# A change to a kernel

A Trainium2 kernel in raw Bass. Each change is traced through the code before it is run; then its result is given, and at the end why.

## The inputs

From the reference program:

~~~python
D_MODEL = 2048
BATCH = 1
SEQ = 256
DEPTH = 1
N_META = 16
D_ATTN = D_MODEL // 2
N_HEADS_SB = 16
HEAD_DIM_SB = D_ATTN // N_HEADS_SB
D_POOL = D_MODEL // 4
POOL_WINDOWS = (2, 4, 8, 16)
N_POOL_GROUPS = len(POOL_WINDOWS)
POOL_GROUP_DIM = D_POOL // N_POOL_GROUPS
D_CONV = D_MODEL // 4
CONV_WIDTH = 31
D_MIX = D_ATTN + D_POOL + D_CONV
D_IN_PROJ = 3 * D_ATTN + D_POOL + 2 * D_CONV
D_FF = ((8 * D_MODEL + 3 * 256 - 1) // (3 * 256)) * 256
BLOCK_Q = 128
EPS = 1e-6
kernel_name = "hybrid_stickbreak_pool_conformer_trunk"
_drawn_inputs = setup_inputs
def setup_inputs(seed: int = 0) -> dict:
    key = jax.random.key(seed)
    ks = jax.random.split(key, 20)
    f32 = jnp.float32
    def nrm(k, shape, scale):
        return jax.random.normal(k, shape, f32) * scale
    def gain(k, shape):
        return 1.0 + 0.05 * jax.random.normal(k, shape, f32)
    return {
        "x": nrm(ks[0], (BATCH, SEQ, D_MODEL), 1.0),
        "meta_tokens": nrm(ks[1], (N_META, D_MODEL), 1.0),
        "pre_mix_g": gain(ks[2], (DEPTH, D_MODEL)),
        "w_in": nrm(ks[3], (DEPTH, D_MODEL, D_IN_PROJ), D_MODEL ** -0.5),
        "w_pool": nrm(ks[4], (DEPTH, N_POOL_GROUPS, POOL_GROUP_DIM, POOL_GROUP_DIM), POOL_GROUP_DIM ** -0.5),
        "pool_scale": gain(ks[5], (DEPTH, D_POOL)),
        "w_dw": nrm(ks[6], (DEPTH, CONV_WIDTH, D_CONV), CONV_WIDTH ** -0.5),
        "b_dw": nrm(ks[7], (DEPTH, D_CONV), 0.02),
        "conv_ln_g": gain(ks[8], (DEPTH, D_CONV)),
        "conv_ln_b": nrm(ks[9], (DEPTH, D_CONV), 0.02),
        "w_pw": nrm(ks[10], (DEPTH, D_CONV, D_CONV), D_CONV ** -0.5),
        "mix_out_g": gain(ks[11], (DEPTH, D_MIX)),
        "w_out": nrm(ks[12], (DEPTH, D_MIX, D_MODEL), D_MIX ** -0.5),
        "post_mix_g": gain(ks[13], (DEPTH, D_MODEL)),
        "pre_ffn_g": gain(ks[14], (DEPTH, D_MODEL)),
        "w_gate": nrm(ks[15], (DEPTH, D_MODEL, D_FF), D_MODEL ** -0.5),
        "w_up": nrm(ks[16], (DEPTH, D_MODEL, D_FF), D_MODEL ** -0.5),
        "w_down": nrm(ks[17], (DEPTH, D_FF, D_MODEL), D_FF ** -0.5),
        "post_ffn_g": gain(ks[18], (DEPTH, D_MODEL)),
    }
def setup_inputs(seed=0):
    import zlib
    import numpy as np
    out = dict(_drawn_inputs(seed))
    spreads = {}
    factors = {'pool_scale': 2.684, 'b_dw': 3.513, 'conv_ln_b': 7.02}
    for name, (base, spread) in spreads.items():
        noise = np.random.default_rng([zlib.crc32(name.encode()), seed]).standard_normal(out[name].shape)
        drawn = base * np.exp(spread * noise) if base else spread * noise
        out[name] = __import__('jax').numpy.asarray(drawn.astype(out[name].dtype))
    for name, factor in factors.items():
        out[name] = (out[name] * factor).astype(out[name].dtype)
    return out
~~~

## The kernel

This version passes the check below. Parts that the changes do not touch are left out, as marked.

~~~python
from contextlib import ExitStack
import concourse.bass as bass
from concourse import mybir
F32 = mybir.dt.float32
F32R = mybir.dt.float32r
ALU = mybir.AluOpType
ACT = mybir.ActivationFunctionType
AX = mybir.AxisListType
P = 128
EPS = 1e-6
NEG = -1e30
WSLOTS = 4
CK = 4
BLK = 256
DCOLS = 512
LAG = 3
WARM_LOAD, WARM_ROWS, WARM_PARTS, WARM_FFN = 26, 10, 4, 30
def build_trunk(nc, x, meta, pre_mix_g, w_in, w_pool, pool_scale, w_dw, b_dw, conv_ln_g, conv_ln_b, w_pw,
                mix_out_g, w_out, post_mix_g, pre_ffn_g, w_gate, w_up, w_down, post_ffn_g, out):
    _, SEQ, D = x.shape
    META = meta.shape[0]
    TOK = META + SEQ
    NQ = SEQ // P
    KT = D // P
    TAPS, DC = w_dw.shape[1], w_dw.shape[2]
    NPG, PG = w_pool.shape[1], w_pool.shape[2]
    DP = NPG * PG
    DA = D - DP - DC
    DH = 64
    FF = w_gate.shape[2]
    FT = FF // P
# ... lines 32 to 34 left out
    GROUPS = DA // BLK
    HPG = BLK // DH
# ... lines 37 to 39 left out
    Q_ATT = Q_POOL + 2 * CK
    PER_G = 3 * CK
    Q_OUT = Q_ATT + GROUPS * PER_G
# ... lines 43 to 61 stand in the diff
    POOL_AT = Q_POOL + 2 * CK + LAG + 1
    TAP_ORDER = [(w, t) for pair in range(CT // 2) for w in range(TAPS) for t in (2 * pair, 2 * pair + 1)]
    TAPS_AT, n_taps = {}, 0
    for q in range(TAP_FROM, SC + PER_G + 2):
# ... lines 66 to 89 left out
    with ExitStack() as ctx:
# ... lines 91 to 97 left out
        CE = CK * BLK
        raw = sb_at("raw", [P, WSLOTS, CE], F32, place(4 * WSLOTS * CE))
        w_hi = sb_at("w_hi", [P, WSLOTS, CE], F32R, place(4 * WSLOTS * CE))
        w_lo = sb_at("w_lo", [P, WSLOTS, CE], F32R, place(4 * WSLOTS * CE))
        a_in = place(4 * KT * 2 * TOK)
        u = sb_at("u", [P, KT, 2, TOK], F32R, a_in)
        f_acc = sb_at("f_acc", [P, NQ, D], F32, a_in)
        a_xt = place(4 * KT * SEQ)
        xT = sb_at("xT", [P, KT, SEQ], F32, a_xt)
        gbc = sb_at("gbc", [P, D], F32, a_xt)
        tmp_ffn = sb_at("tmp_ffn", [P, 4, 2 * SEQ], F32, a_xt + 4 * D)
# ... lines 109 to 111 left out
        h2rows = sb_at("h2rows", [P, NQ, D], F32, a_y)
        side = sb_at("side", [P, KT * SEQ], F32, a_y)
        a_c = place(4 * 1152)
        cst = sb_at("cst", [P, 1152], F32, a_c)
        a_ff = place(4 * FT * 2 * SEQ)
        ffn = sb_at("ffn", [P, FT, 2, SEQ], F32R, a_ff)
        AR = (FT - KT) * 2 * SEQ
        arena = sb_at("arena", [P, AR], F32, a_ff + 4 * KT * 2 * SEQ)
        assert top[0] <= nc.sbuf_usable_end
        def carve(tensor, at, *dims):
            n = 1
            for d in dims:
                n *= d
            ap = tensor[:, at:at + n]
            if len(dims) == 2:
                ap = ap.rearrange("p (a b) -> p a b", a=dims[0])
            if len(dims) == 3:
                ap = ap.rearrange("p (a b c) -> p a b c", a=dims[0], b=dims[1])
            return ap, at + n
        ident, c = carve(cst, 0, P)
        ones, c = carve(cst, c, P)
        NV = 4 * KT + PT + 3 * CT
        NB = NV - KT
        vec, c = carve(cst, c, NV)
        dw, c = carve(cst, c, TAPS * CT)
        eps, c = carve(cst, c, 1)
        ss0, c = carve(cst, c, 3)
        r0, c = carve(cst, c, 3)
# ... lines 140 to 146 stand in the diff
        V_LNG, V_LNB = V_BDW + CT, V_BDW + 2 * CT
        wpw, c = carve(side, 0, CT, DC)
        wpl, c = carve(side, c, NPG, PG)
# ... lines 150 to 154 left out
        SM = TOK - META + (TOK - P) + (TOK - 2 * P)
# ... lines 156 to 165 left out
        qb, kb, vb, vT = [None] * 2, [None] * 2, [None] * 2, [None] * 2
# ... lines 167 to 172 left out
        qb[0], c = carve(arena, c, 2, SEQ)
        kb[0], c = carve(arena, c, 2, KPAD)
        vb[0], c = carve(arena, c, 2, KPAD)
        vT[0], c = carve(arena, c, 3, BLK)
        over = c
        qb[1], c = carve(arena, c, 2, SEQ)
        kb[1], c = carve(arena, c, 2, KPAD)
# ... lines 180 to 186 stand in the diff
        xr, e = carve(arena, over, 3, D)
        assert e <= c
        pu, e = carve(arena, over, PT, TOK)
        pw0, e = carve(arena, e, PT, TOK)
        pw1, e = carve(arena, e, PT, TOK)
# ... lines 192 to 195 left out
        accy, e = carve(arena, e, 2, SEQ)
# ... lines 197 to 201 left out
        ps = ctx.enter_context(nc.psum_tensor("ps", [P, 8, 512], F32))
        def sem(name):
            return ctx.enter_context(nc.semaphore(name))
        slot_free = sem("slot_free")
        raw_landed = [sem(f"raw_landed{s}") for s in range(WSLOTS)]
        hi_done, lo_done, chunks_used = sem("hi_done"), sem("lo_done"), sem("chunks_used")
# ... lines 208 to 210 left out
        const_step, const_ready, pads_ready, pads0, lg_done = (
            sem("const_step"), sem("const_ready"), sem("pads_ready"), sem("pads0"), sem("lg_done"))
# ... lines 213 to 225 left out
        v_kept, q_kept, k_kept, vt_made, vt_kept = (
            sem("v_kept"), sem("q_kept"), sem("k_kept"), sem("vt_made"), sem("vt_kept"))
        z_made, zm_done, log_step, sp_done, sum_made, lw_done, wt_done, o_made, o_sq, o_hi, o_acc, o_lo = (
            sem(n) for n in ("z_made", "zm_done", "log_step", "sp_done", "sum_made", "lw_done", "wt_done", "o_made",
                             "o_sq", "o_hi", "o_acc", "o_lo"))
        ssa_made, ra_done, t_done, y_done, y_sq, y_gain, y_acc = (
            sem(n) for n in ("ssa_made", "ra_done", "t_done", "y_done", "y_sq", "y_gain", "y_acc"))
        tiles_added = sem("tiles_added")
# ... lines 234 to 241 stand in the diff
            return w.rearrange("a (kt p) n -> p (a kt) n", p=P)
        win_v, wout_v, wg_v, wu_v, wd_v = tiles(w_in), tiles(w_out), tiles(w_gate), tiles(w_up), tiles(w_down)
        out_v = out.rearrange("a (m p) d -> p (a m) d", p=P)
        block = ctx.enter_context(nc.Block())
        @block.sync
        def _(sp_eng):
            sp_eng.dma_start(xr[0:META, 2, :], meta).then_inc(x_landed[2], 16)
# ... lines 249 to 251 left out
            def load(src, kt, n0, q, slot, kts=CK, cols=BLK, wait=True):
                if wait:
                    sp_eng.wait_ge(lo_done, q - WSLOTS + 1)
                    if not isinstance(q, int):
                        sp_eng.sem_inc(slot_free, 1)
                sp_eng.dma_start(raw[:, slot, :].rearrange("p (k n) -> p k n", k=kts),
                                 src[:, kt:kt + kts, bass.ds(n0, cols)]).then_inc(raw_landed[slot], 16)
# ... lines 259 to 266 left out
            with sp_eng.Fori(0, GROUPS) as g:
                for b, col in enumerate((2 * DA, 0, DA)):
                    for s in range(CK):
                        load(win_v, s * CK, col + g * BLK, g * PER_G + (Q_ATT + b * CK + s), s)
            for n, (part, j) in enumerate(out_parts):
                for s in range(OC):
# ... lines 273 to 286 stand in the diff
                        load(wd_v, 2 * d, i * 2 * DCOLS + b * DCOLS, i * 2 * DCH + (Q_DOWN + b * DCH + d),
                             (b * DCH + d) % WSLOTS, kts=2, cols=DCOLS)
            n = 0
            for m in range(NQ):
                for cols in OUT_PIECES[m]:
                    n += 1
                    sp_eng.wait_ge(res_done, n)
                    sp_eng.dma_start(out_v[:, m, cols], f_acc[:, m, cols]).then_inc(stored, 16)
# ... lines 295 to 347 left out
        def hi_view(ap):
            return ap.bitcast(F32)
        @block.scalar
        def _(act):
            def split_hi(q, slot, turn):
                act.wait_ge(raw_landed[slot], 16 * (turn + 1))
                if not isinstance(q, int) or q >= WSLOTS:
                    act.wait_ge(chunks_used, q - WSLOTS + 1)
                act.activation(w_hi[:, slot, :], raw[:, slot, :], ACT.Copy).then_inc(hi_done, 1)
            def split(q):
                split_hi(q, q % WSLOTS, q // WSLOTS)
            step = [0]
            def inv_rms(dst, src, n, done):
                act.activation(dst, src, ACT.Ln, bias=eps[0:dst.shape[0]], scale=1.0 / n).then_inc(log_step, 1)
                step[0] += 1
                act.wait_ge(log_step, step[0])
                act.activation(dst, dst, ACT.Exp, scale=-0.5).then_inc(done, 1)
# ... lines 365 to 379 left out
            act.copy(vec[:, 0:KT], ps[:, 0, 0:KT]).then_inc(grow_done, 1)
            act.wait_ge(grow_done, 1)
            for kt in range(KT):
                act.wait_ge(u_made, kt + 1)
                act.activation(u[:, kt, 0, :], ps[:, 4 + kt % 4, 0:TOK], ACT.Copy,
                               scale=vec[:, V_PRE + kt:V_PRE + kt + 1]).then_inc(u_hi, 1)
                if kt % CK == CK - 1:
# ... lines 387 to 401 stand in the diff
            def head_pair_out(n):
                kt = n // 2
                o = ps[:, 7, (kt % 2) * SEQ:(kt % 2 + 1) * SEQ]
                act.wait_ge(o_made, kt + 1)
                if kt >= 1:
                    act.wait_ge(o_acc, kt)
                act.activation(sq_o, o, ACT.Square).then_inc(o_sq, 1)
                act.activation(ffn[:, kt, 0, :], o, ACT.Copy, scale=vec[:, V_MIX + kt:V_MIX + kt + 1]).then_inc(o_hi, 1)
# ... lines 410 to 414 left out
            def y_gains(j):
                act.wait_ge(y_sq, j + 1)
                for kt in (2 * j, 2 * j + 1):
                    act.activation(y[:, kt, :], y[:, kt, :], ACT.Copy,
                                   scale=vec[:, V_POST + kt:V_POST + kt + 1]).then_inc(y_gain, 1)
            for q in range(WSLOTS, Q_FFN + CK):
# ... lines 421 to 450 left out
                if Q_ATT <= e < Q_OUT:
                    g, b = (e - Q_ATT) // PER_G, (e - Q_ATT) % PER_G
                    if b % CK == CK - 1:
# ... lines 454 to 465 left out
                        else:
                            if g >= 2:
                                act.wait_ge(z_made, HPG * (g - 1))
                            act.copy(kb[g % 2][:, :, 0:TOK], ps[:, 0:2, 0:TOK]).then_inc(k_kept, 1)
                if q - LAG in VT_AT:
                    g = VT_AT[q - LAG]
                    act.wait_ge(vt_made, g + 1)
                    if g >= 2:
                        act.wait_ge(o_made, HPG // 2 * (g - 1))
# ... lines 475 to 486 stand in the diff
                        act.activation(mf[:, g, :], ps[:, 5 + g // 2, (g % 2) * SEQ:(g % 2 + 1) * SEQ], ACT.Copy,
                                       scale=vec[:, V_PS + g:V_PS + g + 1]).then_inc(pm_done, 1)
                    act.wait_ge(pm_done, NPG)
                    act.activation(sq4, mf, ACT.Square).then_inc(pm_done, 1)
# ... lines 491 to 528 left out
            split(Q_FFN + CK - 1)
            act.wait_ge(ssy_made, 1)
            inv_rms(r1, ps[:, 2, 0:SEQ], D, r1_done)
            y_gains(NOB - 1)
            def keep_rows(n):
# ... lines 534 to 540 stand in the diff
                    act.activation(u[:, kt, 0, 0:SEQ], xT[:, kt, :], ACT.Copy,
                                   scale=vec[:, V_FFN + kt:V_FFN + kt + 1]).then_inc(h2_hi, 1)
                act.activation(sqh[:, j, :], xT[:, 2 * j:2 * j + 2, :].rearrange("p a t -> p (a t)"),
# ... lines 544 to 578 stand in the diff
                    act.wait_ge(chunks_used, q - 3)
                    for m in range(NQ):
                        if n or m:
# ... lines 582 to 595 stand in the diff
        @block.vector
        def _(dve):
            def split_lo(q, slot):
                dve.wait_ge(hi_done, q + 1)
                dve.tensor_tensor(w_lo[:, slot, :], raw[:, slot, :], hi_view(w_hi[:, slot, :]),
                                  ALU.subtract).then_inc(lo_done, 1)
            def split(q):
                split_lo(q, q % WSLOTS)
# ... lines 604 to 613 left out
            for m, n in ((0, 0), (0, 1), (1, 1)):
                half = slice(n * D // 2, (n + 1) * D // 2)
                dve.tensor_scalar(xs[:, m, half], xr[:, m, half], r0[:, m:m + 1], None, ALU.mult).then_inc(xs_dve, 1)
            for kt in range(KT):
                dve.wait_ge(u_hi, kt + 1)
                dve.scalar_tensor_tensor(u[:, kt, 1, :], ps[:, 4 + kt % 4, 0:TOK], vec[:, V_PRE + kt:V_PRE + kt + 1],
                                         hi_view(u[:, kt, 0, :]), ALU.mult, ALU.subtract).then_inc(u_lo, 1)
                if kt % CK == CK - 1:
                    split(kt // CK)
            def masked(n):
                dve.wait_ge(z_made, n + 1)
# ... lines 625 to 631 stand in the diff
                    dve.wait_ge(o_made, n // 2 - 1)
                dve.scalar_tensor_tensor(wt[:, n % 4], ps[:, 5 + n % 2, 0:SM], 0.0, mask,
                                         ALU.min, ALU.add).then_inc(lw_done, 1)
            def head_pair_out(n):
                kt = n // 2
                dve.wait_ge(o_hi, kt + 1)
                dve.scalar_tensor_tensor(ffn[:, kt, 1, :], ps[:, 7, (kt % 2) * SEQ:(kt % 2 + 1) * SEQ],
                                         vec[:, V_MIX + kt:V_MIX + kt + 1], hi_view(ffn[:, kt, 0, :]),
                                         ALU.mult, ALU.subtract).then_inc(o_lo, 1)
                dve.wait_ge(o_sq, kt + 1)
                if kt == 0:
                    dve.tensor_copy(acc_o, sq_o).then_inc(o_acc, 1)
                else:
                    dve.wait_ge(o_acc, kt)
                    dve.tensor_tensor(acc_o, acc_o, sq_o, ALU.add).then_inc(o_acc, 1)
            def both(r):
                return r.rearrange("p (a t) -> p a t", a=1).to_broadcast([P, 2, SEQ])
            def add_squares(j):
# ... lines 650 to 652 left out
                else:
                    dve.wait_ge(y_acc, j)
                    dve.tensor_tensor(accy, accy, sqy[:, j % 2], ALU.add).then_inc(y_acc, 1)
            def input_lo(j):
                for kt in (2 * j, 2 * j + 1):
                    dve.wait_ge(h2_hi, kt + 1)
                    dve.scalar_tensor_tensor(u[:, kt, 1, 0:SEQ], xT[:, kt, :], vec[:, V_FFN + kt:V_FFN + kt + 1],
                                             hi_view(u[:, kt, 0, 0:SEQ]), ALU.mult, ALU.subtract).then_inc(h2_lo, 1)
# ... lines 661 to 672 stand in the diff
                        dve.wait_ge(gate_sig, i + 1)
                        dve.tensor_tensor(glu[:, 2 * i:2 * i + 2, GP:GP + TOK], a_s, sg, ALU.mult).then_inc(glu_done, 1)
                for n in TAPS_AT.get(q, ()):
# ... lines 676 to 682 left out
                    src = glu[:, t, META + w:META + w + SEQ]
                    tap = dw[:, w * CT + t:w * CT + t + 1]
                    if w == 0:
                        dve.tensor_scalar(cy[:, t, :], src, tap, vec[:, V_BDW + t:V_BDW + t + 1],
                                          ALU.mult, ALU.add).then_inc(tap_done, 1)
                    else:
# ... lines 689 to 696 stand in the diff
                    for n in range(NPG):
                        d = 1 << n
                        lo = 2 * d - 1
                        dst = (pw0, pw1)[n % 2]
                        dve.tensor_tensor(dst[:, n:NPG, lo:TOK], src[:, n:NPG, lo:TOK], src[:, n:NPG, lo - d:TOK - d],
                                          ALU.add).then_inc(pool_step, 1)
# ... lines 703 to 705 left out
                        src = dst
# ... lines 707 to 759 left out
            for j in range(NOB + 1):
                if j < NOB:
# ... lines 762 to 764 left out
                    dve.tensor_tensor(th[:, j % 2], y[:, 2 * j:2 * j + 2, :], both(r1), ALU.mult).then_inc(th_done, 1)
                if j == 0:
                    continue
                if j >= 2:
                    input_lo(j - 2)
# ... lines 770 to 817 stand in the diff
                    dve.wait_ge(chunks_used, q - 3)
                    if n == 0:
                        dve.wait_ge(gbc_landed, 16)
# ... lines 821 to 827 stand in the diff
            cols = slice((DN - 1) * DCOLS, DN * DCOLS)
# ... lines 829 to 835 stand in the diff
                for piece in OUT_PIECES[m]:
                    dve.scalar_tensor_tensor(f_acc[:, m, piece], f_acc[:, m, piece], rd[:, m:m + 1],
                                             h2rows[:, m, piece], ALU.mult, ALU.add).then_inc(res_done, 1)
        @block.tensor
        def _(pe):
            def products(q, slot, kts, rhs, outs, first, last, one_bank):
                pe.wait_ge(lo_done, q + 1)
                for k, kt in enumerate(kts):
                    x_hi, x_lo = rhs(kt)
                    for m in range(2):
                        at = slice(k * BLK + m * P, k * BLK + (m + 1) * P)
                        start = first and k == 0
                        pe.matmul(outs[m], w_hi[:, slot, at], x_hi, start=start and not (one_bank and m), stop=False,
                                  skip_group_check=True)
                        pe.matmul(outs[m], w_hi[:, slot, at], x_lo, start=False, stop=False, skip_group_check=True)
                        mm = pe.matmul(outs[m], w_lo[:, slot, at], x_hi, start=False,
                                       stop=last and k == len(kts) - 1, skip_group_check=True)
# ... lines 853 to 860 stand in the diff
                return [ps[:, bank, 0:SEQ], ps[:, bank, SEQ:2 * SEQ]]
            def wide(bank):
                return [ps[:, bank, 0:TOK], ps[:, bank + 1, 0:TOK]]
            def column_sums(dst, srcs, made):
                for n, s in enumerate(srcs):
                    mm = pe.matmul(dst, ones, s, start=n == 0, stop=n == len(srcs) - 1)
                mm.then_inc(made, 1)
# ... lines 868 to 890 left out
            def early_work(q):
# ... lines 892 to 901 left out
                if 0 <= q - TURN_AT < NOB:
# ... lines 903 to 907 left out
                    for kt in (2 * j, 2 * j + 1):
                        for m in range(NQ):
                            at = (kt % 2 * NQ + m) * P
                            mm = pe.transpose(ps[:, 4 + j % 4, at:at + P], xr[:, m, kt * P:(kt + 1) * P], ident)
# ... lines 912 to 926 left out
            proj(Q_POOL, wide(0))
            pe.wait_ge(xt_kept, NOB)
# ... lines 929 to 947 stand in the diff
                if n == 0:
                    pe.wait_ge(const_ready, 2)
                pe.matmul(z[:, 0:SM], negtri, s[:, 0:SM], start=False, stop=False, skip_group_check=True)
                pe.matmul(z[:, P - META:SEQ], negones, s[:, S1:S2], start=False, stop=False, skip_group_check=True)
                n2 = SM - S2
                step = S2 - SEQ
                ends = z[:, SEQ - step:SEQ + step].rearrange("p (a t) -> p a t", a=2)[:, :, step - n2:step]
                pe.matmul(ends, negones, s[:, S2:SM].rearrange("p (a t) -> p a t", a=1).to_broadcast([P, 2, n2]),
                          start=False, stop=True, skip_group_check=True).then_inc(sum_made, 1)
            def values(kt):
                g, t = 2 * kt // HPG, 2 * kt % HPG // 2
                pe.wait_ge(wt_done, 2 * kt + 2)
                if kt:
                    pe.wait_ge(o_lo, kt)
                for k, (at, t0) in enumerate(tiles_of):
                    for e in range(2):
                        mm = pe.matmul(ps[e * DH:(e + 1) * DH, 7, t * SEQ + t0 - META:(t + 1) * SEQ],
                                       vT[g % 2][:, k, t * P + e * DH:t * P + (e + 1) * DH],
                                       wt[:, (2 * kt + e) % 4, at:at + TOK - t0], start=k == 0, stop=k == 2,
# ... lines 967 to 978 stand in the diff
                    if g == 0:
                        pe.wait_ge(pm_done, NPG + 1)
                        pe.wait_ge(pads0, 2)
                    else:
                        pe.wait_ge(lw_done, HPG * g)
                    for m in range(2):
                        for k in range(3):
                            mm = pe.transpose(ps[:, 5 + m, k * P:(k + 1) * P], vb[g % 2][:, m, k * P:(k + 1) * P], ident)
                    mm.then_inc(vt_made, 1)
                if q == PE_MIX:
# ... lines 989 to 991 left out
                    for g in range(NPG):
                        mm = pe.matmul(ps[:, 5 + g // 2, (g % 2) * SEQ:(g % 2 + 1) * SEQ], wpl[:, g, :],
# ... lines 994 to 1073 left out
            pe.wait_ge(y_acc, NOB - 1)
            for h in range(2):
                pe.matmul(ps[:, 2, 0:SEQ], ones, accy[:, h, :], start=h == 0, stop=False)
            pe.wait_ge(y_sq, NOB)
            for h in range(2):
                mm = pe.matmul(ps[:, 2, 0:SEQ], ones, sqy[:, (NOB - 1) % 2, h, :], start=False, stop=h == 1)
# ... lines 1080 to 1112 stand in the diff
                pe.wait_ge(f_lo, d + 1)
                for k in range(2):
# ... lines 1115 to 1121 stand in the diff
                        pe.matmul(o, ffn[:, kt, 0, rows_m], w_lo[:, slot, mv], start=False, stop=False)
                        mm = pe.matmul(o, ffn[:, kt, 1, rows_m], w_hi[:, slot, mv], start=False, stop=last)
# ... lines 1124 to 1132 stand in the diff
                    mm.then_inc(half_made, 1)
_INS = ['x', 'meta_tokens', 'pre_mix_g', 'w_in', 'w_pool', 'pool_scale', 'w_dw', 'b_dw', 'conv_ln_g', 'conv_ln_b',
        'w_pw', 'mix_out_g', 'w_out', 'post_mix_g', 'pre_ffn_g', 'w_gate', 'w_up', 'w_down', 'post_ffn_g']
# ... lines 1136 to 1149 left out
~~~

## The check

Each version is built for the chip and then run in the instruction-level simulator with its race detector on. The run must end, and the outputs must be finite and agree with the reference within bounds. A version can fail by a data race, a semaphore race, a deadlock, NaN or inf, wrong values, a read of memory that it has not written, or a refusal by the build. The simulator fills memory that was never written with NaN and refuses most reads of bytes that still belong to an earlier tile.

## Change 1, to the kernel above

~~~diff
--- before.py
+++ after.py
@@ -43,19 +43,21 @@
     FIRST = 5
     NOB = D // BLK
     Q_FFN = Q_OUT + NOB * CK
-    NFB = FF // BLK
-    Q_DOWN = Q_FFN + 2 * CK * NFB
+    FW = 512
+    NFB = FF // FW
+    FCH = KT // 2
+    Q_DOWN = Q_FFN + 2 * FCH * NFB
     DN = D // DCOLS
     DCH = FT // 2
     SC = (Q_ATT + PER_G)
     C_POOL, C_A, C_GATE = 3 * DA, 3 * DA + DP, 3 * DA + DP + DC
-    def attn_at(n):
+    def pair_at(n):
         g, h = n // HPG, n % HPG
         if g == GROUPS - 1:
-            return Q_OUT + 1 + h + h // 2
-        return SC + PER_G * g + 1 + 2 * h
+            return Q_OUT + 1 + 3 * (h // 2)
+        return SC + PER_G * g + 1 + 4 * (h // 2)
     NH = GROUPS * HPG
-    HEAD_AT = {attn_at(n): n for n in range(NH)}
+    PAIR_AT = {pair_at(n): (n, n + 1) for n in range(0, NH, 2)}
     VT_AT = {SC + PER_G * g - 1: g for g in range(GROUPS)}
     Q_TAPS = Q_POOL + CK
     TAP_FROM, TAP_BUSY = 3 * CK, SC + 1
@@ -140,7 +142,7 @@
         ssd, c = carve(cst, c, NQ, DN)
         sst, c = carve(cst, c, NQ)
         rd, c = carve(cst, c, NQ)
-        r2, c = carve(cst, c, SEQ)
+        r2, c = carve(cst, c, NQ)
         assert c <= 1152
         V_PRE, V_MIX, V_POST, V_FFN = 0, KT, 2 * KT, 3 * KT
         V_PS, V_BDW = 4 * KT, 4 * KT + PT
@@ -180,7 +182,7 @@
         vb[1], c = carve(arena, c, 2, KPAD)
         vT[1], c = carve(arena, c, 3, BLK)
         zm, c = carve(arena, c, 2, SM)
-        lg, c = carve(arena, c, SM)
+        lg, c = carve(arena, c, 2, SM)
         sp, c = carve(arena, c, 2, SM)
         wt, c = carve(arena, c, 4, SM)
         assert c <= AR
@@ -234,8 +236,8 @@
         ssy_made, r1_done, th_done, h2_done, h2_hi, h2_lo, h2_sq, h2_acc, ss2_made, r2_done, rows_made, rows_kept = (
             sem(n) for n in ("ssy_made", "r1_done", "th_done", "h2_done", "h2_hi", "h2_lo", "h2_sq", "h2_acc",
                              "ss2_made", "r2_done", "rows_made", "rows_kept"))
-        gs_done, silu_done, us_done, p_done, f_hi, f_lo = (
-            sem(n) for n in ("gs_done", "silu_done", "us_done", "p_done", "f_hi", "f_lo"))
+        silu_done, p_done, t_made, f_hi, f_lo = (
+            sem(n) for n in ("silu_done", "p_done", "t_made", "f_hi", "f_lo"))
         down_free, dsq_done, f_done, sst_done, rd_done, res_done, half_made = (
             sem(n) for n in ("down_free", "dsq_done", "f_done", "sst_done", "rd_done", "res_done", "half_made"))
         def tiles(w):
@@ -273,14 +275,14 @@
                     q = Q_OUT + n * OC + s
                     kt = (DA // P if part == "side" else 0) + s * CK
                     load(wout_v, kt, j * BLK, q, q % WSLOTS)
-            for s in range(CK):
+            for s in range(FCH):
                 for b, src in enumerate((wg_v, wu_v)):
                     q = Q_FFN + 2 * s + b
-                    load(src, s * CK, 0, q, q % WSLOTS)
+                    load(src, 2 * s, 0, q, q % WSLOTS, kts=2, cols=FW)
             with sp_eng.Fori(1, NFB) as i:
                 for b, src in enumerate((wg_v, wu_v)):
-                    for s in range(CK):
-                        load(src, s * CK, i * BLK, i * 2 * CK + (Q_FFN + b * CK + s), s)
+                    for s in range(FCH):
+                        load(src, 2 * s, i * FW, i * 2 * FCH + (Q_FFN + b * FCH + s), s % WSLOTS, kts=2, cols=FW)
             with sp_eng.Fori(0, DN // 2) as i:
                 for b in range(2):
                     for d in range(DCH):
@@ -387,15 +389,16 @@
                     split(kt // CK)
             def soft(n):
                 act.wait_ge(zm_done, n + 1)
-                if n >= 1:
-                    act.wait_ge(sp_done, n)
-                act.activation(lg, zm[:, n % 2], ACT.Abs).then_inc(log_step, 1)
+                if n >= 2:
+                    act.wait_ge(sp_done, n - 1)
+                l = lg[:, n % 2]
+                act.activation(l, zm[:, n % 2], ACT.Abs).then_inc(log_step, 1)
                 step[0] += 1
                 act.wait_ge(log_step, step[0])
-                act.activation(lg, lg, ACT.Exp, scale=-1.0).then_inc(log_step, 1)
+                act.activation(l, l, ACT.Exp, scale=-1.0).then_inc(log_step, 1)
                 step[0] += 1
                 act.wait_ge(log_step, step[0])
-                act.activation(lg, lg, ACT.Ln, bias=1.0).then_inc(lg_done, 1)
+                act.activation(l, l, ACT.Ln, bias=1.0).then_inc(lg_done, 1)
             def weights(n):
                 act.wait_ge(lw_done, n + 1)
                 act.activation(wt[:, n % 4], wt[:, n % 4], ACT.Exp).then_inc(wt_done, 1)
@@ -475,12 +478,12 @@
                     for m in range(2):
                         act.copy(vT[g % 2][:, :, m * P:(m + 1) * P],
                                  ps[:, 5 + m, 0:KPAD].rearrange("p (k d) -> p k d", k=3)).then_inc(vt_kept, 1)
-                if q - 5 in HEAD_AT:
-                    weights(HEAD_AT[q - 5])
-                if q - 3 in HEAD_AT:
-                    soft(HEAD_AT[q - 3])
-                if q - 7 in HEAD_AT and HEAD_AT[q - 7] % 2:
-                    head_pair_out(HEAD_AT[q - 7])
+                for n in PAIR_AT.get(q - 5, ()):
+                    weights(n)
+                if q - 7 in PAIR_AT:
+                    head_pair_out(PAIR_AT[q - 7][0])
+                for n in PAIR_AT.get(q - 3, ()):
+                    soft(n)
                 if q == PE_MIX + LAG:
                     act.wait_ge(mix_made, 1)
                     for g in range(NPG):
@@ -534,7 +537,7 @@
                 c, m = n // NQ, n % NQ
                 act.wait_ge(rows_made, n + 1)
                 act.wait_ge(th_done, m * NOB // 2 + c + 1)
-                act.copy(h2rows[:, m, c * DCOLS:(c + 1) * DCOLS], ps[:, 3 + n % 4, :]).then_inc(rows_kept, 1)
+                act.copy(h2rows[:, m, c * DCOLS:(c + 1) * DCOLS], ps[:, 4 + n % 4, :]).then_inc(rows_kept, 1)
             for j in range(NOB):
                 act.wait_ge(h2_done, j + 1)
                 for kt in (2 * j, 2 * j + 1):
@@ -544,35 +547,56 @@
                                ACT.Square).then_inc(h2_sq, 1)
                 if j >= NOB // 2:
                     split(Q_FFN + WSLOTS + j - NOB // 2)
-                    keep_rows(j - NOB // 2)
-            split(Q_FFN + 2 * CK)
+                if j in (5, 6):
+                    keep_rows(j - 5)
+            def gate_bank(odd):
+                return 4 * odd
+            def silu(i, odd, end):
+                act.wait_ge(chunks_used, i * 2 * FCH + end)
+                for m in range(NQ):
+                    if not (isinstance(i, int) and i == 0):
+                        act.wait_ge(p_done, i * NQ + (m - 1) + 1)
+                    act.activation(tmp_ffn[:, m, :], ps[:, gate_bank(odd) + m, :], ACT.Silu,
+                                   scale=r2[:, m:m + 1]).then_inc(silu_done, 1)
+            def hidden_hi(i, odd):
+                act.wait_ge(t_made, i + 1)
+                for b in range(2):
+                    act.copy(ffn[:, bass.ds(4 * i + 2 * b, 2), 0, :],
+                             ps[:, gate_bank(odd) + b, :].rearrange("p (a t) -> p a t", a=2)).then_inc(f_hi, 1)
+            def splits(i, a, b):
+                for s in range(a, b):
+                    split_hi(i * 2 * FCH + (Q_FFN + s), s % WSLOTS, i * (2 * FCH // WSLOTS) + (Q_FFN + s) // WSLOTS)
+            splits(0, 8, 11)
+            keep_rows(2)
+            keep_rows(3)
+            splits(0, 11, 15)
             keep_rows(4)
             keep_rows(5)
-            act.wait_ge(ss2_made, 1)
-            inv_rms(r2, ps[:, 7, 0:SEQ], D, r2_done)
-            split(Q_FFN + 2 * CK + 1)
-            split(Q_FFN + 2 * CK + 2)
-            def silu(i):
-                act.wait_ge(gs_done, i + 1)
-                act.activation(tmp_ffn[:, 1, :], tmp_ffn[:, 0, :], ACT.Silu).then_inc(silu_done, 1)
+            splits(0, 15, 19)
             keep_rows(6)
             keep_rows(7)
             act.wait_ge(rows_kept, 2 * DN)
             act.sem_inc(down_free, 4)
             act.dma_start(gbc[:, :], post_ffn_g.to_broadcast([P, D])).then_inc(gbc_landed, 16)
-            silu(0)
-            for s in range(3, 2 * CK):
-                split(Q_FFN + 2 * CK + s)
-            silu0 = Q_FFN + 2 * CK
-            with act.Fori(1, NFB - 1) as i:
-                silu(i)
-                for s in range(2 * CK):
-                    split_hi(i * 2 * CK + (silu0 + s), s % WSLOTS, i * 2 + (silu0 + s) // WSLOTS)
-            silu(NFB - 1)
-            for q in range(Q_DOWN, Q_DOWN + DN * DCH + 4):
+            act.wait_ge(ss2_made, 1)
+            inv_rms(r2, ps[:, 7, 0:NQ], D, r2_done)
+            act.wait_ge(r2_done, 1)
+            silu(0, 0, Q_FFN + 2 * FCH)
+            splits(0, 19, 24)
+            hidden_hi(0, 0)
+            splits(0, 24, 28)
+            def act_block(i, odd):
+                silu(i, odd, Q_FFN + FCH)
+                splits(i, 12, 24)
+                hidden_hi(i, odd)
+                splits(i, 24, 28)
+            with act.Fori(0, NFB // 2) as j:
+                act_block(2 * j + 1, 1)
+                act_block(2 * j + 2, 0)
+            for q in range(Q_DOWN + 12, Q_DOWN + DN * DCH + 4):
                 if q < Q_DOWN + DN * DCH:
                     split(q)
-                if q == Q_DOWN + 4:
+                if q == Q_DOWN + 12:
                     act.preload_act_table_set("natural_log_exp_and_others")
                 n, rest = (q - 4 - Q_DOWN) // DCH, (q - 4 - Q_DOWN) % DCH
                 if q - 4 >= Q_DOWN and rest == DCH - 1 and n < DN - 1:
@@ -582,14 +606,14 @@
                             act.wait_ge(dsq_done, NQ * n + m)
                         if m:
                             act.wait_ge(f_done, NQ * n + 1)
-                        act.activation(tmp_ffn[:, 0, :], ps[:, 2 + 2 * (n % 2) + m, :], ACT.Square,
+                        act.activation(tmp_ffn[:, 0, :], ps[:, 4 + 2 * (n % 2) + m, :], ACT.Square,
                                        accum_out=ssd[:, m, n:n + 1]).then_inc(dsq_done, 1)
                     act.wait_ge(dsq_done, NQ * (n + 1))
                     act.sem_inc(down_free, 1)
             for m in range(NQ):
                 act.wait_ge(half_made, m + 1)
                 act.wait_ge(dsq_done, NQ * (DN - 1) + m)
-                act.activation(tmp_ffn[:, 0, :], ps[:, 2 + 2 * ((DN - 1) % 2) + m, :], ACT.Square,
+                act.activation(tmp_ffn[:, 0, :], ps[:, 4 + 2 * ((DN - 1) % 2) + m, :], ACT.Square,
                                accum_out=ssd[:, m, DN - 1:DN]).then_inc(dsq_done, 1)
                 act.wait_ge(sst_done, m + 1)
                 inv_rms(rd[:, m:m + 1], sst[:, m:m + 1], D, rd_done)
@@ -625,7 +649,7 @@
                 dve.tensor_tensor(zm[:, n % 2], ps[:, 5 + n % 2, 0:SM], mask, ALU.add).then_inc(zm_done, 1)
             def softplus(n):
                 dve.wait_ge(lg_done, n + 1)
-                dve.scalar_tensor_tensor(sp[:, n % 2], zm[:, n % 2], 0.0, lg, ALU.max, ALU.add).then_inc(sp_done, 1)
+                dve.scalar_tensor_tensor(sp[:, n % 2], zm[:, n % 2], 0.0, lg[:, n % 2], ALU.max, ALU.add).then_inc(sp_done, 1)
             def log_weights(n):
                 dve.wait_ge(sum_made, n + 1)
                 if n >= 4:
@@ -661,12 +685,12 @@
             for q in range(WSLOTS, Q_FFN + CK):
                 if q < Q_FFN + CK - 1:
                     split(q)
-                if q - 5 in HEAD_AT:
-                    log_weights(HEAD_AT[q - 5])
-                if q - 3 in HEAD_AT:
-                    masked(HEAD_AT[q - 3])
-                if q - 7 in HEAD_AT and HEAD_AT[q - 7] % 2:
-                    head_pair_out(HEAD_AT[q - 7])
+                for n in PAIR_AT.get(q - 5, ()):
+                    log_weights(n)
+                for n in PAIR_AT.get(q - 3, ()):
+                    masked(n)
+                if q - 7 in PAIR_AT:
+                    head_pair_out(PAIR_AT[q - 7][0])
                 for i in range(2):
                     if q - 4 == Q_CONV + 2 * i * CK + 2 * CK - 1:
                         dve.wait_ge(a_kept, i + 1)
@@ -689,8 +713,8 @@
                         dve.wait_ge(tap_done, n - 1)
                         dve.scalar_tensor_tensor(cy[:, t, :], src, tap, cy[:, t, :],
                                                  ALU.mult, ALU.add).then_inc(tap_done, 1)
-                if q - 3 in HEAD_AT:
-                    softplus(HEAD_AT[q - 3])
+                for n in PAIR_AT.get(q - 3, ()):
+                    softplus(n)
                 if q == POOL_AT:
                     dve.wait_ge(pu_kept, 2)
                     src = pu
@@ -770,48 +794,44 @@
                 pair = slice(2 * j - 2, 2 * j)
                 dve.wait_ge(th_done, j)
                 dve.tensor_tensor(xT[:, pair, :], th[:, (j - 1) % 2], xT[:, pair, :], ALU.add).then_inc(h2_done, 1)
-                if j in (6, 7):
-                    split(Q_FFN + WSLOTS + j - 6)
+                if j >= 5:
+                    split(Q_FFN + WSLOTS + j - 5)
             input_lo(NOB - 1)
-            for q in range(Q_FFN + WSLOTS + 2, Q_FFN + 2 * CK + 2):
-                split(q)
-            def halves(ap):
-                return ap.rearrange("p (a t) -> p a t", a=2)
-            def gate_evac(i, end=Q_FFN + CK):
-                dve.wait_ge(chunks_used, i * 2 * CK + end)
-                dve.tensor_tensor(halves(tmp_ffn[:, 0, :]), halves(ps[:, 0, :]), both(r2), ALU.mult).then_inc(gs_done, 1)
-            def up_evac(i):
-                dve.wait_ge(chunks_used, i * 2 * CK + (Q_FFN + 2 * CK))
-                dve.tensor_tensor(halves(tmp_ffn[:, 2, :]), halves(ps[:, 1, :]), both(r2), ALU.mult).then_inc(us_done, 1)
-                dve.wait_ge(silu_done, i + 1)
-                dve.wait_ge(us_done, i + 1)
-                dve.tensor_tensor(tmp_ffn[:, 3, :], tmp_ffn[:, 1, :], tmp_ffn[:, 2, :], ALU.mult).then_inc(p_done, 1)
-                sl, us, p = (tmp_ffn[:, n, :].rearrange("p (a t) -> p a t", a=2) for n in (1, 2, 3))
-                dve.tensor_tensor(ffn[:, bass.ds(2 * i, 2), 0, :], sl, us, ALU.mult).then_inc(f_hi, 1)
-                dve.wait_ge(f_hi, i + 1)
-                dve.wait_ge(p_done, i + 1)
-                dve.tensor_tensor(ffn[:, bass.ds(2 * i, 2), 1, :], p, hi_view(ffn[:, bass.ds(2 * i, 2), 0, :]),
-                                  ALU.subtract).then_inc(f_lo, 1)
-            dve.wait_ge(r2_done, 1)
+            def hidden(i, odd):
+                dve.wait_ge(chunks_used, i * 2 * FCH + (Q_FFN + 2 * FCH))
+                if not (isinstance(i, int) and i == 0):
+                    dve.wait_ge(t_made, i)
+                for m in range(NQ):
+                    dve.wait_ge(silu_done, i * NQ + m + 1)
+                    dve.scalar_tensor_tensor(tmp_ffn[:, 2 + m, :], ps[:, 4 * odd + 2 + m, :], r2[:, m:m + 1],
+                                             tmp_ffn[:, m, :], ALU.mult, ALU.mult).then_inc(p_done, 1)
+            def hidden_lo(i, odd):
+                for b in range(2):
+                    dve.wait_ge(f_hi, i * 2 + b + 1)
+                    kts = bass.ds(4 * i + 2 * b, 2)
+                    dve.tensor_tensor(ffn[:, kts, 1, :], ps[:, 4 * odd + b, :].rearrange("p (a t) -> p a t", a=2),
+                                      hi_view(ffn[:, kts, 0, :]), ALU.subtract).then_inc(f_lo, 1)
+            def splits(i, a, b):
+                for s in range(a, b):
+                    split_lo(i * 2 * FCH + (Q_FFN + s), s % WSLOTS)
+            splits(0, 8, 19)
             dve.wait_ge(rows_made, 2 * DN)
-            gate_evac(0, Q_FFN + 2 * CK - 1)
-            split(Q_FFN + 2 * CK + 2)
-            up_evac(0)
-            for s in range(3, 2 * CK):
-                split(Q_FFN + 2 * CK + s)
-            with dve.Fori(1, NFB - 1) as i:
-                gate_evac(i)
-                for s in range(CK):
-                    split_lo(i * 2 * CK + (Q_FFN + 2 * CK + s), s)
-                up_evac(i)
-                for s in range(CK):
-                    split_lo(i * 2 * CK + (Q_FFN + 3 * CK + s), s)
-            gate_evac(NFB - 1)
-            for q in range(Q_DOWN, Q_DOWN + DN * DCH + 4):
+            hidden(0, 0)
+            splits(0, 19, 24)
+            hidden_lo(0, 0)
+            splits(0, 24, 28)
+            def dve_block(i, odd):
+                splits(i, 12, 20)
+                hidden(i, odd)
+                splits(i, 20, 24)
+                hidden_lo(i, odd)
+                splits(i, 24, 28)
+            with dve.Fori(0, NFB // 2) as j:
+                dve_block(2 * j + 1, 1)
+                dve_block(2 * j + 2, 0)
+            for q in range(Q_DOWN + 12, Q_DOWN + DN * DCH + 4):
                 if q < Q_DOWN + DN * DCH:
                     split(q)
-                if q == Q_DOWN + 3:
-                    up_evac(NFB - 1)
                 n, rest = (q - 4 - Q_DOWN) // DCH, (q - 4 - Q_DOWN) % DCH
                 if q - 4 >= Q_DOWN and rest == DCH - 1 and n < DN - 1:
                     cols = slice(n * DCOLS, (n + 1) * DCOLS)
@@ -821,7 +841,7 @@
                     for m in reversed(range(NQ)):
                         if m == 0:
                             dve.wait_ge(dsq_done, NQ * n + 1)
-                        dve.tensor_tensor(f_acc[:, m, cols], ps[:, 2 + 2 * (n % 2) + m, :], gbc[:, cols],
+                        dve.tensor_tensor(f_acc[:, m, cols], ps[:, 4 + 2 * (n % 2) + m, :], gbc[:, cols],
                                           ALU.mult).then_inc(f_done, 1)
                     dve.wait_ge(f_done, NQ * (n + 1))
                     dve.sem_inc(down_free, 1)
@@ -829,7 +849,7 @@
             for m in range(NQ):
                 dve.wait_ge(dsq_done, NQ * (DN - 1) + m + 1)
                 dve.tensor_reduce(sst[:, m:m + 1], ssd[:, m, :], AX.X, ALU.add).then_inc(sst_done, 1)
-                dve.tensor_tensor(f_acc[:, m, cols], ps[:, 2 + 2 * ((DN - 1) % 2) + m, :], gbc[:, cols],
+                dve.tensor_tensor(f_acc[:, m, cols], ps[:, 4 + 2 * ((DN - 1) % 2) + m, :], gbc[:, cols],
                                   ALU.mult).then_inc(f_done, 1)
                 dve.wait_ge(rd_done, m + 1)
                 dve.wait_ge(f_done, NQ * (DN - 1) + m + 1)
@@ -853,8 +873,6 @@
                 mm.then_inc(chunks_used, 1)
             def normed(kt, lo=0):
                 return u[:, kt, 0, lo:TOK], u[:, kt, 1, lo:TOK]
-            def ffn_input(kt):
-                return u[:, kt, 0, 0:SEQ], u[:, kt, 1, 0:SEQ]
             def merged(kt):
                 return ffn[:, kt, 0, :], ffn[:, kt, 1, :]
             def two(bank):
@@ -929,19 +947,22 @@
             proj(Q_POOL + CK, wide(pool_bank[1]))
             tiles_of = ((S0, META), (S1, P), (S2, 2 * P))
             def scores(n):
-                g, t, half = n // HPG, n % HPG // 2, slice(n % 2 * DH, n % 2 * DH + DH)
-                z = ps[:, 5 + n % 2, :]
+                g, t = n // HPG, n % HPG // 2
                 pe.wait_ge(k_kept, g + 1)
                 pe.wait_ge(q_kept, g + 1)
                 if g == 0:
                     pe.wait_ge(pads0, 2)
                 if n >= 2:
-                    pe.wait_ge(lw_done, n - 1)
+                    pe.wait_ge(lw_done, n)
                 pe.wait_ge(vt_kept, 2 * (g + 1))
                 for k, (at, t0) in enumerate(tiles_of):
-                    mm = pe.matmul(z[:, at:at + TOK - t0], kb[g % 2][half, t, k * P:(k + 1) * P],
-                                   qb[g % 2][half, t, t0 - META:SEQ], start=k == 0, stop=k == 2, skip_group_check=True)
-                mm.then_inc(z_made, 1)
+                    for e in range(2):
+                        half = slice(e * DH, e * DH + DH)
+                        mm = pe.matmul(ps[:, 5 + e, at:at + TOK - t0], kb[g % 2][half, t, k * P:(k + 1) * P],
+                                       qb[g % 2][half, t, t0 - META:SEQ], start=k == 0, stop=k == 2,
+                                       skip_group_check=True)
+                        if k == 2:
+                            mm.then_inc(z_made, 1)
             def later_sums(n):
                 z, s = ps[:, 5 + n % 2, :], sp[:, n % 2]
                 pe.wait_ge(sp_done, n + 1)
@@ -967,12 +988,12 @@
                                        skip_group_check=True)
                 mm.then_inc(o_made, 1)
             def side_work(q):
-                if q - 4 in HEAD_AT and HEAD_AT[q - 4] % 2:
-                    values(HEAD_AT[q - 4] // 2)
-                if q - 2 in HEAD_AT:
-                    later_sums(HEAD_AT[q - 2])
-                if q in HEAD_AT:
-                    scores(HEAD_AT[q])
+                if q - 4 in PAIR_AT:
+                    values(PAIR_AT[q - 4][0] // 2)
+                for n in PAIR_AT.get(q - 2, ()):
+                    later_sums(n)
+                if q in PAIR_AT:
+                    scores(PAIR_AT[q][0])
                 if q in VT_AT:
                     g = VT_AT[q]
                     pe.wait_ge(v_kept, g + 1)
@@ -1080,33 +1101,62 @@
             mm.then_inc(ssy_made, 1)
             for _ in range(WARM_FFN):
                 pe.matmul(ps[:, 4, 0:SEQ], ffn[:, 0, 0, 0:P], ffn[:, 0, 0, :], start=True, stop=True)
-            def fresh_input(kt):
-                pe.wait_ge(h2_lo, kt + 1)
-                return ffn_input(kt)
-            for s in range(CK):
-                if s == CK - 1:
-                    pe.wait_ge(h2_acc, NOB - 1)
-                    column_sums(ps[:, 7, 0:SEQ], [accy[:, 0, :], accy[:, 1, :]], ss2_made)
+            def row_products(q, slot, s, bank, fresh):
+                pe.wait_ge(lo_done, q + 1)
+                for k in range(2):
+                    kt = 2 * s + k
+                    if fresh:
+                        pe.wait_ge(h2_lo, kt + 1)
+                    w = slice(k * FW, (k + 1) * FW)
+                    for m in range(NQ):
+                        o, rows_m = ps[:, bank + m, :], slice(m * P, (m + 1) * P)
+                        pe.matmul(o, u[:, kt, 0, rows_m], w_hi[:, slot, w], start=kt == 0, stop=False)
+                        pe.matmul(o, u[:, kt, 0, rows_m], w_lo[:, slot, w], start=False, stop=False)
+                        mm = pe.matmul(o, u[:, kt, 1, rows_m], w_hi[:, slot, w], start=False, stop=kt == KT - 1)
+                mm.then_inc(chunks_used, 1)
+            for s in range(FCH):
                 for b in range(2):
                     q = Q_FFN + 2 * s + b
-                    products(q, q % WSLOTS, range(s * CK, (s + 1) * CK), ffn_input if b else fresh_input, two(b),
-                             s == 0, s == CK - 1, True)
-                    for m in range(0 if b else NQ):
-                        n = NQ * s + m
+                    row_products(q, q % WSLOTS, s, 2 * b, b == 0)
+                    for m in range(NQ if s % 2 and not b else 0):
+                        c = s // 2
+                        n = NQ * c + m
                         if n >= 4:
                             pe.wait_ge(rows_kept, n - 3)
                         for k in range(4):
-                            mm = pe.transpose(ps[:, 3 + n % 4, k * P:(k + 1) * P],
-                                              xT[:, s * 4 + k, m * P:(m + 1) * P], ident)
+                            mm = pe.transpose(ps[:, 4 + n % 4, k * P:(k + 1) * P],
+                                              xT[:, c * 4 + k, m * P:(m + 1) * P], ident)
                         mm.then_inc(rows_made, 1)
-            def ffn_block(q0, bank):
-                for s in range(CK):
-                    products(q0 + s, s, range(s * CK, (s + 1) * CK), ffn_input, two(bank), s == 0, s == CK - 1, True)
-            with pe.Fori(1, NFB) as i:
-                pe.wait_ge(gs_done, i)
-                ffn_block(i * 2 * CK + Q_FFN, 0)
-                pe.wait_ge(us_done, i)
-                ffn_block(i * 2 * CK + (Q_FFN + CK), 1)
+            pe.wait_ge(h2_acc, NOB - 1)
+            pe.wait_ge(rows_kept, 2 * DN)
+            for m in range(NQ):
+                for h in range(2):
+                    mm = pe.matmul(ps[:, 7, m:m + 1], accy[:, h, m * P:(m + 1) * P], ones[:, 0:1], start=h == 0, stop=h == 1)
+            mm.then_inc(ss2_made, 1)
+            def turn_hidden(i, odd):
+                pe.wait_ge(p_done, i * NQ + NQ)
+                for a in range(4):
+                    for m in range(NQ):
+                        at = (a % 2 * NQ + m) * P
+                        mm = pe.transpose(ps[:, 4 * odd + a // 2, at:at + P], tmp_ffn[:, 2 + m, a * P:(a + 1) * P], ident)
+                mm.then_inc(t_made, 1)
+            def ffn_block(i, odd):
+                for b in range(2):
+                    for s in range(FCH):
+                        row_products(i * 2 * FCH + (Q_FFN + b * FCH + s), s % WSLOTS, s, 4 * odd + 2 * b, False)
+                        if b == 0 and s == 3:
+                            turn_hidden(i - 1, 1 - odd)
+            for i in (1, 2):
+                if i == 1:
+                    pe.wait_ge(r2_done, 1)
+                else:
+                    pe.wait_ge(f_lo, 2 * (i - 1))
+                ffn_block(i, i % 2)
+            with pe.Fori(1, NFB // 2) as j:
+                pe.wait_ge(f_lo, 4 * j)
+                ffn_block(2 * j + 1, 1)
+                pe.wait_ge(f_lo, 4 * j + 2)
+                ffn_block(2 * j + 2, 0)
             def down_products(n, d, halves):
                 slot = (n * DCH + d) % WSLOTS
                 pe.wait_ge(lo_done, Q_DOWN + n * DCH + d + 1)
@@ -1115,7 +1165,7 @@
                     kt = 2 * d + k
                     mv = slice(k * DCOLS, (k + 1) * DCOLS)
                     for m in halves:
-                        o = ps[:, 2 + 2 * (n % 2) + m, :]
+                        o = ps[:, 4 + 2 * (n % 2) + m, :]
                         rows_m = slice(m * P, (m + 1) * P)
                         first, last = d == 0 and k == 0, d == DCH - 1 and k == 1
                         pe.matmul(o, ffn[:, kt, 0, rows_m], w_hi[:, slot, mv], start=first, stop=False)
@@ -1124,9 +1174,13 @@
                 return mm
             for n in range(DN):
                 pe.wait_ge(down_free, 2 * n + 2)
+                if n == 0:
+                    pe.wait_ge(f_lo, 2 * (NFB - 1))
                 whole = DCH if n < DN - 1 else DCH - LAST
                 for d in range(whole):
                     down_products(n, d, range(NQ)).then_inc(chunks_used, 1)
+                    if n == 0 and d == 3:
+                        turn_hidden(NFB - 1, 0)
                 for m in range(NQ if whole < DCH else 0):
                     for d in range(whole, DCH):
                         mm = down_products(n, d, [m])
~~~

### Trace

1. The hunks in order.
 - Constants: FW=512, FCH=8, and NFB=FF//FW with FF=5632 gives 11. Q_DOWN=Q_FFN+2·8·11=Q_FFN+176, unchanged. `pair_at`/`PAIR_AT` replace the per-head schedule.
 - `r2` shrinks to [P,2]; `lg` gains a second buffer.
 - Semaphores gs_done and us_done go; t_made comes.
 - SP loads: FFN chunks become 2 k-tiles × 512 columns.
 - ACT: `soft`, the pair schedule, rows kept from banks 4–7, new `silu`, `hidden_hi`, `splits`, down banks 4–7.
 - DVE: `softplus`, the pair schedule, `hidden`, `hidden_lo`, new split ranges.
 - PE: paired `scores`, `row_products`, r2 sums in bank 7, `turn_hidden`, new block loops, down banks.

2. Space. `lg` adds 416 fp32 per partition (SM = 256+144+16), which is 1664 bytes. The start of the arena carve is in lines left out, so the sum cannot be formed. `cst` shrinks.

3. Attention pairs. `scores` writes bank 5+e and waits `lw_done, n`, so both heads of the preceding pair have left banks 5 and 6. The two `z_made` increments sit on the two k==2 matmuls, and the Trainium skill says matmuls complete in program order. `soft(n)` waits `sp_done, n - 1` before reusing `lg[:, n % 2]`, which closes that reuse. Could the three-chunk spacing of the last group stall? Scores at q+3 need `log_weights` at DVE iteration q+5. Its split needs chunks_used q+2, which PE has already reached. No cycle shows there.

4. FFN loads. A slot holds 4·256 = 1024 elements = 2·512. Block 0's order 2s+b matches PE's `q = Q_FFN + 2 * s + b`. Later blocks use b·8+s on both sides. Below, "chunk r" means Q_FFN+r.

5. Block 0. Gate takes banks 0,1; up takes 2,3; row transposes take 4–7. Bank 2 held the y square sum; the first gate product waits h2_lo, which follows th_done and r1, so bank 2 is free. Transposes for n=0..7 follow chunks 2, 6, 10 and 14. ACT keeps rows 0,1 at j=5,6, rows 2,3 after split 10 (needs chunk 6 used), rows 4,5 after split 14 (needs chunk 10), and rows 6,7 after split 18 (needs chunk 14). The PE wait `rows_kept, n - 3` at n=7 needs 4, already kept. DVE splits 4–7 run at j=5..8, then 8–18. No stall appears.

6. Row sums. `ps[:, 7, m:m + 1]` is written after `rows_kept, 2 * DN`, so the transposes in bank 7 have been read. The second start clears bits only, and column 0 is already summed, so its data stays. The result is one value per token on partitions, matching `r2` [P,2] and its use as a per-partition scale.

7. `gbc` and `tmp_ffn` lie over xT. The DMA follows rows_kept 8, which follows all transposes and h2_lo 16. The `silu` writes follow ss2_made as well.

8. Block 0's gating. `silu(0, 0, ...)` has an integer i of 0, so the p_done wait is skipped. It needs chunks_used Q_FFN+16, and PE can supply this. DVE `hidden(0,0)` has no t_made wait and raises p_done to 1, then 2. ACT splits chunks 19–23, PE finishes chunk 19 and runs `turn_hidden(0, 0)` on p_done 2, then `hidden_hi` raises f_hi to 2. ACT then does `splits(0, 24, 28)`, so its last hi chunk is 27. DVE reaches 27 too.

9. First trip of the ACT loop, j=0: `act_block(1, 1)`. It begins with `silu(i, odd, Q_FFN + FCH)`, waiting for chunks_used 16+Q_FFN+8; chunks up to 23 satisfy that. The i is symbolic, so `if not (isinstance(i, int) and i == 0)` is true and `act.wait_ge(p_done, i * NQ + (m - 1) + 1)` runs.
 - m=0: the value is 2+(-1)+1 = 2. Block 0 gave 2, so it passes.
 - m=1: the value is 2+0+1 = 3.

10. Who makes p_done 3? The only increment is in `hidden`, once per m: `hidden(0)` gives 1 and 2; `hidden(1)` with m=0 gives 3. Is this legitimate pacing that DVE can serve while ACT waits? `dve_block(1,1)` starts with `splits(i, 12, 20)`. Its first `split_lo` is chunk 16+12 = 28, with `dve.wait_ge(hi_done, q + 1)`.

11. Hi chunk 28 is made by ACT's `splits(i, 12, 24)` in `act_block`, placed after `silu`. ACT is inside `silu` at m=1 and cannot reach it. So ACT waits for p_done 3, and DVE cannot reach the `hidden(1)` that makes it until ACT splits chunk 28. Even without that DVE split, `hidden(1)` waits `chunks_used` at 16+Q_FFN+16, that is chunks 28–31 used, and these also need ACT's splits.

12. Could another engine free it? PE in block 1 stops at chunk 28, in `pe.wait_ge(lo_done, q + 1)`. SP can only refill raw slots. No printed line other than `hidden` increments p_done. The tile being protected, `tmp_ffn[:, 1]`, was last read when p_done became 2, so the demand for 3 reaches one step into the current block.

13. Remaining places, briefly. PE's f_lo waits at loop trip j ask 4j and 4j+2, two per finished block, which fits. The down phase's n=0 waits f_lo 20, blocks 0–9, before reusing banks 4,5. down_free starts at 4 and each n adds 2, against waits 2, 4, 6, 8. All these come later than the stall or are consistent.

14. Weighing. The wait of step 9 lies on every schedule: at i=1, m=1, ACT needs p_done 3 while DVE needs hi chunk 28 from ACT. No earlier fault follows from the printed lines. The forecast is a deadlock in FFN block 1, with ACT, DVE and PE all stopped and no output stored.

Verdict before the run: it deadlocks (chance of passing: 3 in 100).

### Result

The version deadlocked.

~~~text
DeadlockException: Deadlock detected!
simulate(): machine quiescent with 42 timeline(s) still parked — deadlock:
  core 0 I-1860: parked on SemWait { wait: SyncWait { sync_type: semaphore, id: 200, ant_name: Some("p_done"), wait_mode: sem_ge_reg, wait_value: None, wait_reg: Some("Activation_tmp_1857") }, receive_overhead_ns: 8 }
  core 0 I-3295: parked on SemWait { wait: SyncWait { sync_type: semaphore, id: 105, ant_name: Some("hi_done"), wait_mode: sem_ge_reg, wait_value: None, wait_reg: Some("DVE_tmp_3292") }, receive_overhead_ns: 7 }
  core 0 I-371: parked on SemWait { wait: SyncWait { sync_type: semaphore, id: 106, ant_name: Some("lo_done"), wait_mode: sem_ge_reg, wait_value: None, wait_reg: Some("SP_tmp_368") }, receive_overhead_ns: 0 }
  core 0 I-7311: parked on SemWait { wait: SyncWait { sync_type: semaphore, id: 106, ant_name: Some("lo_done"), wait_mode: sem_ge_imm, wait_value: Some(133), wait_reg: None }, receive_overhead_ns: 29 }
[cut]
~~~

## Trying a fix

Steps 9 to 12 found it: ACT's `p_done` wait, DVE's `hi_done` wait and the `lo_done` 133 wait fit that cycle. The repair makes silu wait for block i-1's read of `tmp_ffn[:, m, :]`, count `(i - 1) * NQ + m + 1`.

~~~diff
--- before.py
+++ after.py
@@ -556,5 +556,5 @@
                 for m in range(NQ):
                     if not (isinstance(i, int) and i == 0):
-                        act.wait_ge(p_done, i * NQ + (m - 1) + 1)
+                        act.wait_ge(p_done, i * NQ + (m + 1) - NQ)
                     act.activation(tmp_ffn[:, m, :], ps[:, gate_bank(odd) + m, :], ACT.Silu,
                                    scale=r2[:, m:m + 1]).then_inc(silu_done, 1)
~~~

With NQ = 2 the wait asks 2i-1 and 2i, both supplied by `hidden(i - 1)`, and still covers the reader of each `tmp_ffn` half. ACT can then split chunk 28 and beyond. `turn_hidden` waits for both products before it overwrites the gate banks, and the `f_lo` waits cover reuse two blocks later. The risk is a race or wrong value in the later blocks or the down phase, which the deadlock kept from running. Chance of passing: 85 in 100.

The patched version passed the check.

The run confirms that the lower count ends the deadlock and that the loop and the down phase finish with correct values; the patched version was not run on a chip. The patch cures the fault: the wait still covers the read it protects and asks for nothing from the current block. It gives up no part of the change.

## Why change 1 failed

The deciding rule is from the code: an in-order instruction stream must not wait for an increment that depends on its own later work. Before the change, silu's wait for `gs_done, i + 1` protected the tile: DVE ran `gate_evac(i)` only after `up_evac(i - 1)` had read it. A chip would hang too (not run): the Trainium skill's page on debugging hangs names unsatisfiable semaphore waits as a cause.

The trace in hindsight. Steps 9 to 11 decided it, and they hold. So do the `f_lo` and `down_free` waits of step 13.

The result agrees with step 12: SP and another engine, likely PE, are parked on `lo_done`, so neither can free ACT. Step 2 left the arena sum open because its start is in lines left out; the version was built and simulated, so space did not refuse it. Its last words are loose: the tensor `cst` keeps its 1152 columns, and only the part carved for `r2` shrinks. The later phases of step 13 were not reached in the failing run; the patched version, which differs only in the wait, ran them through.

To carry over. When a loop body gains a wait that guards a buffer's reuse, compute the value for each inner index in the first trip that executes it, compare it with the count at the previous block's read, and check that no later work of the waiting engine is needed to reach it.
